# A change to a kernel

A Trainium2 kernel in Tile. Each change is traced through the code before it is run; then its result is given, and at the end why.

## The inputs

From the reference program:

~~~python
D_MODEL = 2048
BATCH = 1
SEQ = 256
DEPTH = 1
DEC_BATCH = 8
DEC_SEQ = 4
PAST_LEN = 2048
PAGE_SIZE = 128
LRU_WIDTH = D_MODEL // 2
LRU_BLOCKS = 8
LRU_BS = LRU_WIDTH // LRU_BLOCKS
LRU_C = 8.0
CONV_W = 4
GLA_HEADS = 4
GLA_DK = D_MODEL // 4 // GLA_HEADS
GLA_DV = D_MODEL // 2 // GLA_HEADS
GLA_RANK = 16
GLA_TAU = 16.0
GLA_CHUNK = 64
MLSTM_HEADS = 4
MLSTM_WIDTH = D_MODEL // 2
MLSTM_DH = MLSTM_WIDTH // MLSTM_HEADS
MLSTM_QKV_BS = 4
MLSTM_NB = MLSTM_WIDTH // MLSTM_QKV_BS
MLSTM_CHUNK = 64
D_FF = 4 * D_MODEL
N_BRANCH = 3
EPS = 1e-6
SPLIT_SIZES = (LRU_WIDTH, GLA_HEADS * GLA_DK, GLA_HEADS * GLA_DK, GLA_HEADS * GLA_DV, GLA_RANK,
               GLA_HEADS * GLA_DV, MLSTM_WIDTH, MLSTM_WIDTH, 2 * MLSTM_HEADS, N_BRANCH * D_MODEL)
D_IN = (LRU_WIDTH + 2 * GLA_HEADS * GLA_DK + 2 * GLA_HEADS * GLA_DV + GLA_RANK
        + 2 * MLSTM_WIDTH + 2 * MLSTM_HEADS + N_BRANCH * D_MODEL)
kernel_name = 'hybrid_rglru_gla_mlstm_decoder_step'
~~~

The reference program's inputs, by name, type and shape:

~~~text
x_prompt: float32 [1, 256, 2048]
x_sample: float32 [8, 4, 2048]
c_prompt: float32 [1, 2048]
c_sample: float32 [8, 2048]
state_lru_h: float32 [1, 8, 1024]
state_lru_conv: float32 [1, 8, 3, 1024]
state_gla: float32 [1, 8, 4, 128, 256]
state_mlstm_C: float32 [1, 8, 4, 256, 256]
state_mlstm_n: float32 [1, 8, 4, 256]
state_mlstm_m: float32 [1, 8, 4]
state_mlstm_conv: float32 [1, 8, 3, 1024]
w_ada: float32 [1, 2048, 12288]
b_ada: float32 [1, 12288]
g_norm1: float32 [1, 2048]
g_norm2: float32 [1, 2048]
w_in: float32 [1, 2048, 12312]
lru_conv_w: float32 [1, 4, 1024]
lru_conv_b: float32 [1, 1024]
lru_w_a: float32 [1, 8, 128, 128]
lru_b_a: float32 [1, 1024]
lru_w_x: float32 [1, 8, 128, 128]
lru_b_x: float32 [1, 1024]
lru_lam: float32 [1, 1024]
gla_w_g2: float32 [1, 16, 512]
gla_b_g: float32 [1, 512]
gla_g_norm: float32 [1, 256]
ml_conv_w: float32 [1, 4, 1024]
ml_conv_b: float32 [1, 1024]
ml_w_q: float32 [1, 256, 4, 4]
ml_w_k: float32 [1, 256, 4, 4]
ml_w_v: float32 [1, 256, 4, 4]
ml_b_if: float32 [1, 8]
ml_g_norm: float32 [1, 256]
w_br_lru: float32 [1, 1024, 2048]
w_br_gla: float32 [1, 1024, 2048]
w_br_ml: float32 [1, 1024, 2048]
w_out: float32 [1, 2048, 2048]
w_ff1: float32 [1, 2048, 8192]
w_ff2: float32 [1, 8192, 2048]
g_final: float32 [2048]
~~~

## The kernel

This version passes the check below. Parts that the changes do not touch are left out, as marked.

~~~python
import math
from contextlib import ExitStack, contextmanager, nullcontext
import concourse.bass as bass
import concourse.tile as tile
from concourse import mybir
from concourse._compat import with_exitstack
F32 = mybir.dt.float32
F32R = mybir.dt.float32r
AF = mybir.ActivationFunctionType
ALU = mybir.AluOpType
AX = mybir.AxisListType
P = 128
D = 2048
KT = D // P
NP = 256
NB = 8
TS = 4
NS = NB * TS
N = NP + NS
EPS = 1e-6
BIG = 3.4028235e38
SH1, SC1, GT1, SH2, SC2, GT2 = range(6)
STAGES = [(0, 1, 0), (1, 2, 2), (2, 4, 4), (4, 8, 8), (8, 12, 16), (12, 16, 24)]
NPRE = 6
CONSTS = [("ident", 128), ("eye", 32), ("seq", 4), ("ends", 8), ("smask", 32), ("slo", 32),
          ("glo", 128), ("causal", 128), ("bdm", 128), ("hsel", 4), ("head", 4), ("half", 2)]
PARAMS = [("bada", 96), ("g1", 16), ("lcw", 32), ("lcb", 8), ("mcw", 32), ("mcb", 8), ("ba", 8), ("bx", 8), ("lam", 8),
# ... lines 28 to 30 left out
def _offsets(spec):
    off, at = {}, 0
    for n, w in spec:
        off[n] = (at, w)
        at += w
    return off, at
COFF, CW = _offsets(CONSTS)
POFF, PW = _offsets(PARAMS)
B_LRU, B_Q, B_GATE, B_MX, B_MO, B_MG = 0, 2, 6, 8, 10, 12
@with_exitstack
def trunk(ctx, tc, io):
    nc = tc.nc
    PSUM = bass.MemoryType.PSUM
    V, S, G, T, Q = nc.vector, nc.scalar, nc.gpsimd, nc.tensor, nc.sync
    cp = ctx.enter_context(tc.tile_pool(name="cp", bufs=1))
    big = ctx.enter_context(tc.tile_pool(name="big", bufs=1))
    wp = ctx.enter_context(tc.tile_pool(name="wp", bufs=3))
    sp = ctx.enter_context(tc.tile_pool(name="sp", bufs=2))
    pm = ctx.enter_context(tc.tile_pool(name="pm", bufs=4, space=PSUM))
    px = ctx.enter_context(tc.tile_pool(name="px", bufs=2, space=PSUM))
    pi = ctx.enter_context(tc.tile_pool(name="pi", bufs=1, space=PSUM))
    pa = ctx.enter_context(tc.tile_pool(name="pa", bufs=1, space=PSUM))
    ring = ctx.enter_context(tc.tile_pool(name="ring", bufs=1))
    ctx.enter_context(tc.manual_schedule(engines={mybir.EngineType.SP}))
    uid = [0]
    def nm(s):
        uid[0] += 1
        return f"{s}_{uid[0]}"
    def slot(i, dt=F32):
        return big.tile([P, 8, N], dt, tag=f"s{i}", name=nm(f"s{i}"))
    def flat(t):
        return t.rearrange("p a n -> p (a n)")
    def misc():
        return px.tile([P, 512], F32, tag="px", name=nm("px"))
    def longp():
        return pi.tile([P, 512], F32, tag="pi", name=nm("pi"))
    def sc(shape, tag, bufs=2):
        return sp.tile(shape, F32, tag=tag, name=nm(tag), bufs=bufs)
    con = cp.tile([P, CW], F32, tag="con", name="con")
    par = cp.tile([P, PW], F32, tag="par", name="par")
    G.dma_start(par[:, 0:112], io["par"][:, 0:112])
    def C(n):
        a, w = COFF[n]
        return con[:, a:a + w]
    def Pm(n):
        a, w = POFF[n]
        return par[:, a:a + w]
    ident, eye = C("ident"), C("eye")
    ones = cp.tile([P, P], F32, tag="ones", name="ones")
    V.memset(ones, 1.0)
    eps = cp.tile([P, 1], F32, tag="eps", name="eps")
    V.memset(eps, EPS)
    def row(n):
        return sp.tile([P, N], F32, tag=f"r_{n}", name=nm("row"), bufs=1)
    def t288(dt=F32):
        return sp.tile([P, N], dt, tag="t288", name=nm("t288"), bufs=5)
    def resets(t, val, one, step):
        G.memset(t, one)
        G.memset(t[:, 0:NP:step], val)
        G.memset(t[:, NP:N:TS], val)
        return t
    def head_bcast(p, r, w=N):
        def f(h):
            T.matmul(p[:, 0:w], ident[:, 32 * h:32 * h + 1].to_broadcast([P, P]), r[:, 0:w], start=True, stop=True)
        return f
    at = {"raw": (None,), "hi": (None,), "lo": (None,), "n": 0}
    bufs = {"raw": 3, "hi": 3, "lo": 3}
    def weight_tile(kind):
        i = at[kind][at["n"] % len(at[kind])]
        dt = F32 if kind == "raw" else F32R
        if i is None:
            return wp.tile([P, 1024], dt, tag=kind, name=nm(kind), bufs=bufs[kind])
        if i == "st":
            return sp.tile([P, 1028], dt, tag="st", name=nm("st"), bufs=2)[:, 0:1024]
        return flat(slot(i, dt))[:, 0:1024]
    def weight_tiles():
        at["n"] += 1
        return [weight_tile(n) for n in ("raw", "hi", "lo")]
    fetched = []
    def fetch(w, blk, g, kg=2, ahead=True):
        with tc.high_priority() if ahead else nullcontext():
            raw, hi, lo = (t.rearrange("p (k m) -> p k m", k=kg) for t in weight_tiles())
            Q.dma_start(raw, w[blk, g].rearrange("p (k m) -> p k m", k=kg))
        return raw, hi, lo, ahead
    def halve(raw, hi, lo, ahead, first=()):
        with (tc.high_priority() if ahead else nullcontext()):
            with ExitStack() as behind:
                for i in pace["hpins"]:
                    behind.enter_context(tc.issue_after(i.ins))
                pace["hi"] = S.activation(hi, raw, AF.Copy)
            with ExitStack() as behind:
                for i in pace["pins"]:
                    behind.enter_context(tc.issue_after(i.ins))
                for k, i in enumerate(first or (None,)):
                    r = slice(k, k + 1) if i else slice(None)
                    with tc.issue_after(i.ins) if i else nullcontext():
                        pace["lo"] = V.tensor_tensor(out=lo[:, r], in0=raw[:, r], in1=hi[:, r].bitcast(F32), op=ALU.subtract)
        return hi, lo
    def stream(*a, behind=None, **ka):
        g = stream_(*a, **ka)
        while True:
            with tc.issue_after(behind.ins) if behind else nullcontext():
                if next(g, g) is g:
                    return
            yield
    def stream_(w, blk, act, kt, evac, g0=0, width=512, ahead=True, k0=0, kg=2, take=None, keep=None, first=()):
        nm_t = width // P
        pss = take or [pm.tile([P, 512], F32, tag="mm", name=nm("mm")) for _ in range(nm_t)]
        for g in range(k0 // kg, kt // kg):
            first_ = first if g == k0 // kg else ()
            hi, lo = halve(*(fetched.pop(0) if fetched else fetch(w, blk, g0 + g, kg, ahead)), first_)
            turns = [(m, kk) for m in range(nm_t) for kk in range(kg)]
            if first_:
                turns = [(m, kk) for kk in range(kg) for m in range(nm_t)]
            for m, kk in turns:
                k = kg * g + kk
                xh, xl = act(k)
                ms = slice(m * P, (m + 1) * P)
                T.matmul(pss[m][:, :N], hi[:, kk, ms], xh, start=k == k0 and not take, stop=False)
                T.matmul(pss[m][:, :N], hi[:, kk, ms], xl, start=False, stop=False)
                pace["last"] = T.matmul(pss[m][:, :N], lo[:, kk, ms], xh, start=False, stop=k == kt - 1 and keep is None)
                if k == kt - 1 and keep is None:
                    with tc.high_priority():
                        evac(m, pss[m][:, :N])
            yield
        if keep is not None:
            keep.extend(pss)
    def fetch_pair(w, blk, k):
        raw, hi, lo = (t.rearrange("p (b m) -> p b m", b=2) for t in weight_tiles())
        for b in range(2):
            Q.dma_start(raw[:, b], w[blk + b, k // 2][:, 512 * (k % 2):512 * (k % 2) + 512])
        return raw, hi, lo
    def halve_pair(raw, hi, lo, b0=0, b1=2, which="hl"):
        with tc.high_priority():
            if "h" in which:
                pace["hi"] = S.activation(hi[:, b0:b1], raw[:, b0:b1], AF.Copy)
            if "l" in which:
                pace["lo"] = V.tensor_tensor(out=lo[:, b0:b1], in0=raw[:, b0:b1], in1=hi[:, b0:b1].bitcast(F32), op=ALU.subtract)
    def stream_pair(got, act, k, turn, evacs, take=None, keep=None):
        raw, hi, lo = got
        xh, xl = act(k)
        for b in turn:
            new = not take
            pss = take or [pm.tile([P, 512], F32, tag="mm", name=nm("mm")) for _ in range(4)]
# ... lines 175 to 189 left out
    def every(p, skip=0):
        pace.update(every=p.split(), n=-skip)
# ... lines 192 to 204 left out
    @contextmanager
    def first_and_last(to):
        bb = tc.nc.cur_bb.bb
        n = len(bb.instructions)
        yield
        for i in list(bb.instructions)[n:]:
            if i.engine == mybir.EngineType.PE:
                to["beside"] = i
    side = []
    def beside(g):
        side.append(g)
        return g
    def finish(g):
        while g in side:
            if next(g, side) is side:
                side.remove(g)
    def halves(a, b):
        return lambda k: a[:, k, :] if k < 8 else b[:, k - 8, :]
# ... lines 223 to 230 left out
    S.activation(th9, ct, AF.Tanh, scale=0.5)
    S.activation(sc([P, 1], "warm", 1), th9[:, 0, 0:1], AF.Sqrt, bias=eps, scale=0.0)
    V.scalar_tensor_tensor(th9, th9, 1.0, ct, ALU.add, ALU.mult)
    silc = cp.tile([P, KT * 9 + 23], F32, tag="silc", name="silc")
    V.memset(silc[:, KT * 9:], 0.0)
    V.tensor_scalar(silc[:, 0:KT * 9].rearrange("p (k c) -> p k c", k=KT), th9, 0.5, None, ALU.mult)
    mod = cp.tile([P, 6, KT, 9], F32, tag="mod", name="mod")
    modf = mod.rearrange("p j k c -> p (j k c)")
    bada = Pm("bada").rearrange("p (j k) -> p j k", j=6)
    def by_feature(ps, h, n):
        t = t288()[:, 0:n]
        V.transpose(t, ps[:, 256 * h:256 * h + n])
        return t.rearrange("p (m c) -> p m c", c=32)
    slots = {"ids": (None,), "n": 1}
    halves_of = {}
    def raw_tile():
        i = slots["ids"][slots["n"] % len(slots["ids"])]
        slots["n"] += 1
        if i is None:
            return [ring.tile([P, 2048], F32, tag="ag", name=nm("ag"))]
        if i in ("xh", "xl"):
            if i not in halves_of:
                halves_of[i] = flat(big.tile([P, KT, N], F32, tag=i, name=nm(i)))[:, 0:4096].rearrange("p (i m) -> p i m", i=2), [0, 1]
# ... lines 254 to 256 left out
        if i == "st":
            return [sp.tile([P, 1028], F32, tag="st", name=nm("st"), bufs=2)[:, 0:1024] for _ in range(2)]
        return [flat(slot(i))[:, 0:2048]]
    def cond_product(name, load, each, cols, finish):
        acc_ = []
        def products(raw, q):
            if not acc_:
                acc_.append(pa.tile([P, 512], F32, tag="pa", name=nm("pa")))
# ... lines 265 to 274 left out
        def end():
            hs = range(-(-cols // 1024))
            for h in hs:
                with tc.high_priority():
                    finish(h, by_feature(acc_[0], h, min(256, cols // 4 - 256 * h)))
        n = KT // each
        for q in range(n):
            def ld(q=q):
                raw = raw_tile()
                load(raw, q)
                return raw
            yield name, ld, lambda raw, q=q: products(raw, q), end if q == n - 1 else None
    def ada_finish(kind, k0=0):
        def finish(h, pv):
            n = pv.shape[1]
            r = slice(k0 + 8 * h, k0 + 8 * h + n)
            o = mod[:, kind, r, :]
            V.tensor_tensor(out=o, in0=pv[:, :, 0:9], in1=bada[:, kind, r].unsqueeze(2).to_broadcast([P, n, 9]), op=ALU.add)
            if kind in (SC1, SC2):
                gg = Pm("g1" if kind == SC1 else "g2")
                V.scalar_tensor_tensor(o, o, 1.0, gg[:, r].unsqueeze(2).to_broadcast([P, n, 9]), ALU.add, ALU.mult)
        return finish
    wada, wad1 = io["wada"], io["wad1"]
    def silu_c(k):
        return silc[:, 9 * k:9 * k + 32]
    def ada(kind):
        def load(raw, k):
            if len(raw) == 2:
                for h in range(2):
                    Q.dma_start(raw[h], wada[kind - GT1, h, k])
            else:
                Q.dma_start(raw[0].rearrange("p (h m) -> p h m", h=2), wada[kind - GT1, :, k].rearrange("h p m -> p h m"))
        return cond_product(kind, load, 1, 2048, ada_finish(kind))
    def first(s):
        k0, k1, u0 = STAGES[s]
        n = k1 - k0
        def load(raw, q):
            w = 2048 // len(raw)
            for h, r in enumerate(raw):
                Q.dma_start(r, wad1[u0 + q, :, w * h:w * h + w])
        def finish(h, pv):
            ada_finish(SC1, k0)(0, pv[:, 0:n])
            ada_finish(SH1, k0)(0, pv[:, n:2 * n])
        return cond_product(f"first{s}", load, 8 // n, 256 * n, finish)
    done = set()
    held = []
    ahead_of = []
    def units():
        for i in range(len(STAGES)):
            yield from first(i)
        for k in (GT1, SH2, SC2, GT2):
            yield from ada(k)
    left = units()
    def load_one():
        u = next(left, None)
        if u:
            held.append((u[0], u[1](), u[2], u[3]))
    def visit(n=99):
        for _ in range(min(n, len(held))):
            name, raw, products, end = held.pop(0)
            products(raw)
            if end:
                end()
                done.add(name)
    def behind_sides():
        return tc.issue_after(pace["beside"]) if pace["beside"] else nullcontext()
    def step(cs):
        for c in cs:
# ... lines 343 to 349 left out
            elif c == "W":
                ws.append(sp.tile([P, 1028], F32, tag="st", name=nm("st"), bufs=2)[:, 0:512].rearrange("p (k c) -> p k c", k=KT))
# ... lines 352 to 359 left out
    def narrow():
        ps = misc()
        for k in range(KT):
            j = k % 4
            T.matmul(ps[32 * j:32 * j + 32, :N], ws[0][:, k], xin(k), start=k < 4, stop=k >= KT - 4, skip_group_check=True)
        S.copy(sm, ps[:, :N])
    def drain(n):
        while n not in done:
            if not held:
                load_one()
            visit()
# ... lines 371 to 385 left out
    lasts = []
    def inv_sqrt(r, src, **ka):
        with tc.high_priority():
            t = t288()
            V.transpose(t, src)
            c = sc([P, N // 32], "rsc", 1)
            S.activation(c, t[:, 0:N:32], AF.Sqrt, **ka)
            V.reciprocal(c, c)
            V.transpose(r.rearrange("p (a b) -> p a b", b=32), c.unsqueeze(2).to_broadcast([P, N // 32, 32]))
        return r
    def rstd_of(ps):
        return inv_sqrt(row("lf"), ps[:, :N], bias=eps, scale=1.0 / D)
    def smp(a):
        return a[..., NP:N].rearrange("p k (b t) -> p k b t", b=NB)
    def modulate_one(k):
        x = (xa, xb)[k // 8][:, k % 8]
        xs = x[:, NP:N].rearrange("p (b t) -> p b t", b=NB)
        for kind, op in ((SC1, ALU.mult), (SH1, ALU.add)):
            V.tensor_tensor(out=xs, in0=xs, in1=mod[:, kind, k, 1:9].unsqueeze(2).to_broadcast([P, NB, TS]), op=op)
        S.activation(xh[:, k, 0:NP], x[:, 0:NP], AF.Identity, bias=mod[:, SH1, k, 0:1], scale=mod[:, SC1, k, 0:1])
        pace["xh"] = S.activation(xh[:, k, NP:N], x[:, NP:N], AF.Copy)
        V.tensor_scalar(x[:, 0:NP], x[:, 0:NP], mod[:, SC1, k, 0:1], mod[:, SH1, k, 0:1], ALU.mult, ALU.add)
        pace["mod"] = V.tensor_tensor(out=xl[:, k], in0=x, in1=xh[:, k].bitcast(F32), op=ALU.subtract)
        return pace["mod"]
    def modulate(k0, k1):
        n = min(2, k1 - k0)
        first = [modulate_one(k) for k in range(k0, k0 + n)]
        for k in range(k0 + n, k1, 2):
            x, r = (xa, xb)[k // 8][:, k % 8:k % 8 + 2], slice(k, k + 2)
            for i in range(2):
                V.tensor_scalar(x[:, i, 0:NP], x[:, i, 0:NP], mod[:, SC1, k + i, 0:1], mod[:, SH1, k + i, 0:1], ALU.mult, ALU.add)
            xs = smp(x)
            for kind, op in ((SC1, ALU.mult), (SH1, ALU.add)):
                V.tensor_tensor(out=xs, in0=xs, in1=mod[:, kind, r, 1:9].unsqueeze(3).to_broadcast([P, 2, NB, TS]), op=op)
            split(xh[:, r, :], xl[:, r, :], x)
        return first
    def split(dst_h, dst_l, src):
        n = src.shape[1]
        step = 2 if len(src.shape) == 3 else n
        for a in range(0, n, step):
            r = slice(a, min(a + step, n))
            pace["xh"] = S.activation(dst_h[:, r], src[:, r], AF.Copy)
            pace["mod"] = V.tensor_tensor(out=dst_l[:, r], in0=src[:, r], in1=dst_h[:, r].bitcast(F32), op=ALU.subtract)
    xh = big.tile([P, KT, N], F32R, tag="xh", name="xh1")
    xl = big.tile([P, KT, N], F32R, tag="xl", name="xl1")
# ... lines 431 to 444 left out
    def normalize(k, n):
        t = (xa, xb)[k // 8][:, k % 8:k % 8 + n, :]
        V.tensor_tensor(out=t, in0=t, in1=rs.unsqueeze(1).to_broadcast([P, n, N]), op=ALU.mult)
    with tc.high_priority():
        normalize(0, 1)
    def act1(k):
        return xh[:, k, :], xl[:, k, :]
    win = io["win"]
    def warm(n):
        with tc.high_priority(), tc.issue_after(pace["prod"].ins):
            ps = misc()
            for _ in range(n):
                T.matmul(ps[:, 0:P], ones, ones, start=True, stop=True)
    def to_slot(dst, base):
        def f(m, p):
            S.copy(dst[:, base + m, :], p)
        return f
    slots.update(ids=(8, 9), n=0)
# ... lines 463 to 465 left out
    slots.update(ids=(4, 5, 6, 7, 3, None, "st"), n=0)
# ... lines 467 to 477 left out
    sm = cp.tile([P, N], F32, tag="sm", name="sm")
    def start_of(j, onv=(0,)):
        _, dst, base = early[j]
        def f(m, p):
            if m in onv:
                pace["adds"].append(V.tensor_copy(dst[:, base + m, :], p))
            else:
                pace["copies"].append(S.copy(dst[:, base + m, :], p))
        return f
    def added_to(j):
        _, dst, base = early[j]
        def f(m, p):
            pace["adds"].append(V.tensor_tensor(out=dst[:, base + m, :], in0=dst[:, base + m, :], in1=p, op=ALU.add))
        return f
    def begin(i, p):
        every(p)
        assert f"first{i}" in done
        with tc.high_priority():
            return modulate(*STAGES[i][0:2])
# ... lines 497 to 569 left out
        S.activation(e, e, AF.Exp, scale=-1.0)
# ... lines 571 to 573 left out
        V.tensor_tensor(out=s, in0=s, in1=e, op=ALU.mult)
        V.tensor_tensor(out=z, in0=s, in1=s, op=ALU.mult)
# ... lines 576 to 579 left out
        V.tensor_tensor(out=a_, in0=a_, in1=s, op=ALU.mult)
# ... lines 581 to 624 left out
        V.tensor_tensor(out=st, in0=aa[:, :, NP:N:TS], in1=Pm("h0").rearrange("p (k b) -> p k b", k=8), op=ALU.mult)
        V.tensor_tensor(out=thi[:, :, NP:N:TS], in0=thi[:, :, NP:N:TS], in1=st, op=ALU.add)
# ... lines 627 to 683 left out
    sg = slot(2)
    def gate_silu(base):
        def f(m, p):
            th = t288()
            pace["gate"] = S.activation(th, p, AF.Tanh, scale=0.5)
            V.scalar_tensor_tensor(sg[:, base + m, :], th, 1.0, p, ALU.add, ALU.mult)
        return f
    every(". L L L L V . .")
    slots.update(ids=("st", None, 7, 6), n=0)
    run(stream(win, B_GATE, act1, KT, gate_silu(0)))
    run(stream(win, B_GATE + 1, act1, KT, gate_silu(4)))
    def softlog(dst, p, bias, tmp):
        S.activation(tmp, p, AF.Abs, bias=bias)
        V.tensor_scalar(dst, p, bias, 0.0, ALU.add, ALU.min)
    def by_sequence(qm, q):
        G.memset(qm, 0.0)
        G.tensor_copy(qm.rearrange("p n (b j) -> p n b j", b=NB)[:, :, :, 0:TS], q)
    def copies(t, lo):
        src = ident.rearrange("p (h x g t) -> p g h x t", h=4, x=4, g=2)
        t = t.rearrange("p (v h i) -> p v h i", v=2, h=4)
        to = t.rearrange("p v h (g x r t) -> p v g r h x t", g=2, x=4, r=4)
        V.memset(t.bitcast(F32), 0.0)
        for r in range(4):
            for g in range(2):
                G.tensor_copy(to[:, int(r in lo), g, r], src[:, g])
        return t
    def by_head(dst, src):
        dst = dst.rearrange("p (h i) -> p h i", h=4)
        V.tensor_tensor(out=dst, in0=src.unsqueeze(1).to_broadcast([P, 4, NS]), in1=C("head").unsqueeze(2).to_broadcast([P, 4, NS]), op=ALU.mult)
        return dst
    def parts(dst, src, reps):
        n, w = dst.shape[1:]
        hi, lo = t288(F32R)[:, 0:w], t288(F32R)[:, 0:w]
        S.copy(hi, src)
        V.tensor_tensor(out=lo, in0=src, in1=hi.bitcast(F32), op=ALU.subtract)
        p = misc()[:, 0:n * w].rearrange("p (h e) -> p h e", h=n)
        for h in range(n):
            T.matmul(p[:, h], reps[:, 0, h], hi, start=True, stop=False)
            T.matmul(p[:, h], reps[:, 1, h], lo, start=False, stop=True)
        S.copy(dst, p)
    K_LO, V_LO = (1, 3), (2, 3)
    def by_half(kp, other):
        for i, t in ((1, other), (0, kp)):
            S.activation(t, kp.bitcast(F32), AF.Copy, scale=C("half")[:, i:i + 1])
        return kp, other
    def spread(vx, v, half):
        for b in range(2 * half, 2 * half + 2):
            S.activation(vx[:, b], v.bitcast(F32), AF.Copy, scale=C("seq")[:, b:b + 1])
    def steps(at):
        for s in range(max(at) + 1):
            for f in at.get(s, ()):
                f()
            yield
    def head_sums(rows, sq):
        p = misc()
        for e in range(2):
            for h in range(4):
                T.matmul(p[32 * h:32 * h + 32, :N], ones[:, 0:32], sq[:, 2 * h + e], start=e == 0, stop=e == 1, skip_group_check=True)
        V.tensor_copy(rows, p[:, :N])
    def scaled_rows(y, z, r, h):
        p = misc()
        head_bcast(p, r)(h)
        a = slice(2 * h, 2 * h + 2)
        V.tensor_tensor(out=z[:, a], in0=z[:, a], in1=p[:, :N].unsqueeze(1).to_broadcast([P, 2, N]), op=ALU.mult)
        split(y[0][:, a], y[1][:, a], z[:, a])
    def gather_tokens(dst, h, o):
        p = misc()
        for e in range(2):
            T.matmul(p[:, NS * e:NS * e + NS], o[:, e * P:(e + 1) * P], eye, start=True, stop=True)
        V.tensor_copy(dst[:, 2 * h:2 * h + 2, NP:N], p[:, 0:2 * NS].rearrange("p (e t) -> p e t", e=2))
    def gla():
        kk_, g_cs, ee = slot(3), slot(4), slot(5)
        wg2 = flat(kk_)[:, 4 * N:4 * N + 512]
        G.dma_start(wg2, io["wg2"])
        rm = resets(row("gc"), 0.0, 1.0, 64)
        bg = Pm("bg")
        yield
        yield
        for h in range(4):
            p = misc()
            T.matmul(p[:, :N], wg2[:, h * P:(h + 1) * P], sm, start=True, stop=True)
            softlog(g_cs[:, h, :], p[:, :N], bg[:, h:h + 1], ee[:, h, :])
            if h % 2:
                yield
        S.activation(ee[:, 0:4], ee[:, 0:4], AF.Exp, scale=-1.0)
        yield
        S.activation(ee[:, 0:4], ee[:, 0:4], AF.Ln, bias=1.0)
        V.tensor_tensor(out=g_cs[:, 0:4], in0=g_cs[:, 0:4], in1=ee[:, 0:4], op=ALU.subtract)
        yield
        for h in range(4):
# ... lines 774 to 777 left out
        TAU = 1.0 / 16
        S.activation(ee[:, 0:4], cs, AF.Exp, scale=TAU)
        d_ = g_cs[:, 0:4, :]
        csp, dp = (a[:, :, 0:NP].rearrange("p h (c l) -> p h c l", c=4) for a in (cs, d_))
        V.tensor_tensor(out=dp, in0=csp[:, :, :, 63:64].to_broadcast([P, 4, 4, 64]), in1=csp, op=ALU.subtract)
        css, ds_ = smp(cs), smp(d_)
        V.tensor_tensor(out=ds_, in0=css[:, :, :, 3:4].to_broadcast([P, 4, NB, TS]), in1=css, op=ALU.subtract)
        yield
        S.activation(ee[:, 4:8], cs, AF.Exp, scale=-TAU)
# ... lines 787 to 792 left out
        S.activation(d_, d_, AF.Exp, scale=TAU)
        kd = kk_[:, 0:4, :]
        V.tensor_tensor(out=kd, in0=ke, in1=d_, op=ALU.mult)
        yield
        V.tensor_tensor(out=ke, in0=ke, in1=ee[:, 4:8], op=ALU.mult)
        vtf = flat(slot(4))
        vt = vtf[:, 0:2048].rearrange("p (t e) -> p t e", t=2)
        for t in range(2):
            for q in range(2):
                p = misc()
                for i in range(4):
                    T.transpose(p[:, i * P:(i + 1) * P], vv[:, 4 * q + i, t * P:(t + 1) * P], ident)
                S.copy(vt[:, t, 512 * q:512 * q + 512], p)
            yield
        vs = sc([P, 257], "vs", 1)
        p = misc()
        for h in range(4):
            for e in range(2):
                T.matmul(p[32 * h:32 * h + 32, e * P:(e + 1) * P], vv[:, 2 * h + e, NP:N], ident, start=True, stop=True)
        S.copy(vs[:, 0:256], p[:, 0:256])
        ks = sc([P, P], "gks", 1)
        p = misc()
# ... lines 815 to 852 left out
        for h in range(5):
            if h < 4:
                st = sp.tile([P, 1028], F32, tag="st", name=nm("st"), bufs=2)[:, 0:1024].rearrange("p (c e) -> p c e", c=4)
# ... lines 856 to 883 left out
        kps = kp, kv[:, 1536:2048].rearrange("p (h d) -> p h d", h=4)
        v2 = flat(slot(4, F32R))[:, 0:2048]
        kr, vr = copies(v2[:, 0:1024], K_LO), copies(v2[:, 1024:2048], V_LO)
        yield
        sums = bb[:, 0:N]
        vx2 = v2.rearrange("p (i b e) -> p i b e", i=2, b=4)
        s8 = flat(slot(8))
        gn = sc([P, 2], "gn5", 1)
        V.tensor_scalar(gn, Pm("gn"), 0.5, None, ALU.mult)
        y = []
        tiles, vxs, pos = {}, {}, {}
        def first():
            parts(kp, ks, kr)
            parts(vp[:, 0:2], vs[:, 0:256], vr)
        def second():
            parts(vp[:, 2:4], vs[:, 0:256], vr[:, :, 2:4])
            by_half(*kps)
        def load(n):
            i = n % 4
            tiles[n] = sp.tile([P, 1028], F32, tag="st", name=nm("st"), bufs=2) if i < 2 else s8[:, 1028 * (i - 2):1028 * (i - 1)]
            G.dma_start(tiles[n][:, 0:1024], io["gla"][n])
        def values(h, half):
            vxs[h] = vx2[:, h % 2]
            spread(vxs[h], vp[:, h], half)
        def pair(h):
# ... lines 909 to 915 left out
            T.matmul(po[0:32, 0:256], asb[:, h], vs[:, 0:256], start=False, stop=True, skip_group_check=True)
            for q, s4 in enumerate(s4s):
                update(h, q, s4)
            pos[h] = sc([P, 257], "os", 1)
            S.copy(pos[h][:, 0:256], po[:, 0:256])
        def update(h, q, s4):
            n = 2 * h + q
            for i in range(2):
                pu = misc().rearrange("p (j e) -> p j e", j=2)
                for j in range(2):
                    T.matmul(pu[:, j], kps[j][:, h, :], vxs[h][:, 2 * q + i, :], start=True, stop=True)
                for j in range(2):
                    b = 4 * q + 2 * i + j
                    s = s4[:, 2 * i + j, :]
                    V.scalar_tensor_tensor(s, s, dec[:, h, 4 + b:5 + b], pu[:, j], ALU.mult, ALU.add)
            G.dma_start(io["o_gla_s"][n], tiles[n][:, 0:1024])
        def squares(h):
            a = slice(2 * h, 2 * h + 2)
            for e in range(2):
                g = sg[:, 2 * h + e, :]
                V.scalar_tensor_tensor(g, oT[:, 2 * h + e, :], gn[:, e:e + 1], g, ALU.mult, ALU.mult)
            S.activation(oT[:, a], oT[:, a], AF.Square)
        def result(h):
            if h == 0:
                y.extend([slot(8, F32R), slot(3, F32R)])
            scaled_rows(y, sg, sums, h)
        at = {}
        def do(s, f, *a):
            at.setdefault(s, []).append(lambda: f(*a))
        do(0, first)
        do(1, second)
        for n in range(4):
            do(n // 2, load, n)
        do(1, values, 0, 0)
        do(2, values, 0, 1)
        for h in range(4):
            do(4 + 4 * h, pair, h)
            if h < 2:
                do(7 + 4 * h, load, 2 * h + 4)
                do(7 + 4 * h, load, 2 * h + 5)
        for h in range(1, 4):
            do(4 * h, values, h, 0)
            do(4 * h + 2, values, h, 1)
        for h in range(4):
            do(4 * h + 6, lambda h: gather_tokens(oT, h, pos[h]), h)
            do(4 * h + 7, squares, h)
            do(22 + h, result, h)
        do(20, head_sums, sums, oT)
        do(21, lambda: inv_sqrt(sums, sums, bias=eps, scale=1.0 / 256))
        yield from steps(at)
        ygla.extend(y)
    visit()
    acc = (slot(6), slot(7))
    mrg, ygla, yml, gla_ = [], [], [], []
    def merge(br, y, w):
        for b in range(4):
            if br == 0 and b == 2:
                visit()
                slots.update(ids=(None,), n=0)
                every(". L V . . .")
            if br == 0:
                gt = acc[b // 2][:, 4 * (b % 2):4 * (b % 2) + 4, :]
            elif br == 1:
                gt = ring.tile([P, 2048], F32, tag="ag", name=nm("ag"))[:, 0:4 * N].rearrange("p (k n) -> p k n", k=4)
            else:
                gt = slot(4)[:, 0:4, :]
            run(stream(win, B_MG + 4 * br + b, act1, KT, lambda m, p: S.activation(gt[:, m, :], p, AF.Tanh, scale=0.5)))
            if br == 0 and b == 0:
                finish(lru_)
                gla_.append(beside(gla()))
            if br == 1 and b == 0:
                finish(gla_[0])
# ... lines 988 to 990 left out
            def ev(m, p):
# ... lines 992 to 999 left out
                if br == 2:
                    h, l = mrg[k // 8][:, k % 8, :], mrg[2 + k // 8][:, k % 8, :]
                    S.activation(h, a, AF.Copy, scale=0.5)
                    V.scalar_tensor_tensor(l, a, 0.5, h.bitcast(F32), ALU.mult, ALU.subtract)
            run(stream(w, b, lambda k: (y[0][:, k, :], y[1][:, k, :]), 8, ev))
    slots.update(ids=(None, 7), n=0)
    every(". L L V . .")
# ... lines 1007 to 1010 left out
    def gates():
        lf, gc, ar, mr, rt = (row(n) for n in ("lf", "gc", "ar", "mr", "rt"))
        one, big_ = resets(row("rr"), 0.0, 1.0, NP), None
        def gate_rows(i):
            p = misc()
            sel = t288()[:, 0:P]
            G.tensor_copy(sel.rearrange("p (h i) -> p h i", h=4), eye[:, i:8:2].unsqueeze(2).to_broadcast([P, 4, 32]))
            T.matmul(p[:, :N], sel, sm, start=True, stop=True)
            return p
        pf = gate_rows(1)
        softlog(lf, pf[:, :N], Pm("bf"), rt)
        pI = gate_rows(0)
        V.tensor_scalar(ar, pI[:, :N], Pm("bi"), None, ALU.add)
        yield
        S.activation(rt, rt, AF.Exp, scale=-1.0)
        S.activation(rt, rt, AF.Ln, bias=1.0)
        yield
        V.tensor_tensor(out=lf, in0=lf, in1=rt, op=ALU.subtract)
        V.tensor_tensor_scan(gc, one, lf, 0.0, ALU.mult, ALU.add)
        yield
        V.tensor_tensor(out=ar, in0=ar, in1=gc, op=ALU.subtract)
# ... lines 1032 to 1035 left out
        V.tensor_tensor(out=rt[:, NP:N:TS], in0=ar[:, NP:N:TS], in1=m0, op=ALU.max)
# ... lines 1037 to 1039 left out
        V.tensor_tensor(out=gm, in0=gc, in1=mr, op=ALU.add)
# ... lines 1041 to 1046 left out
        S.activation(xr, gm, AF.Exp, scale=-1.0)
        V.tensor_scalar(rt[:, 0:NP], ar[:, 0:NP], mr[:, NP - 1:NP], None, ALU.subtract)
        def bt(a):
            return a.rearrange("p (b t) -> p b t", b=NB)
        mrs = bt(mr[:, NP:N])
        V.tensor_tensor(out=bt(rt[:, NP:N]), in0=bt(ar[:, NP:N]), in1=mrs[:, :, 3:4].to_broadcast([P, NB, TS]), op=ALU.subtract)
# ... lines 1053 to 1056 left out
        V.tensor_tensor(out=bt(srow[:, 2, :]), in0=m0.unsqueeze(2).to_broadcast([P, NB, TS]), in1=mrs, op=ALU.subtract)
# ... lines 1058 to 1062 left out
        V.tensor_tensor(out=srow[:, 0:2], in0=srow[:, 0:2], in1=eye.unsqueeze(1).to_broadcast([P, 2, NS]), op=ALU.mult)
        scol = sc([P, 2], "scol", 1)
        V.tensor_reduce(out=scol, in_=srow[:, 0:2], axis=AX.X, op=ALU.add)
        csm = sc([P, 4, NB], "csm", 1)
        V.tensor_tensor(out=csm, in0=csr.unsqueeze(1).to_broadcast([P, 4, NB]), in1=C("hsel").unsqueeze(2).to_broadcast([P, 4, NB]), op=ALU.mult)
# ... lines 1068 to 1078 left out
        gates_.update(mr=mr, xr=xr, srow=srow, scol=scol, csb=csb, col=col)
# ... lines 1080 to 1084 left out
    def mlstm():
# ... lines 1086 to 1088 left out
        def bd(dst, w, scale):
            ws = sc([P, 8, 4], "bdw", 1)
            V.tensor_scalar(ws, w.rearrange("p (n d) -> p n d", n=8), scale, None, ALU.mult)
            for n in range(8):
                G.tensor_tensor(out=dst[:, n * P:(n + 1) * P].rearrange("p (g d) -> p g d", g=32),
                                in0=ws[:, n, :].unsqueeze(1).to_broadcast([P, 32, 4]), in1=bdm, op=ALU.mult)
# ... lines 1095 to 1099 left out
        V.tensor_tensor(out=w4, in0=Pm("wk4").rearrange("p (n c d) -> p n c d", n=8, c=4),
                        in1=Pm("wq").rearrange("p (n d) -> p n d", n=8).unsqueeze(2).to_broadcast([P, 8, 4, 4]), op=ALU.mult)
        V.tensor_reduce(out=wqk, in_=w4, axis=AX.X, op=ALU.add)
# ... lines 1103 to 1111 left out
        mr, xr, srow, scol, csb, col = (gates_[n] for n in ("mr", "xr", "srow", "scol", "csb", "col"))
# ... lines 1113 to 1126 left out
        for h in range(4):
            for e in range(2):
                n = 2 * h + e
                T.matmul(p[32 * h:32 * h + 32, e * P:(e + 1) * P], mx[:, n, NP:N], bdv[:, n * P:(n + 1) * P], start=True, stop=True)
        S.copy(vs[:, 0:256], p[:, 0:256])
        ks = sc([P, 256], "mks", 1)
        p = misc()
# ... lines 1134 to 1154 left out
        for n in range(8):
            p = misc()
            T.matmul(p[:, :N], bdv[:, n * P:(n + 1) * P], mc[:, n, :], start=True, stop=True)
            S.copy(tf[:, n, :], p[:, :N])
            if n % 2:
                yield
        qs = e0[:, 2048:2304].rearrange("p (n i) -> p n i", n=8)
        p = misc()
        for n in range(8):
            T.matmul(p[:, n * NS:n * NS + NS], bdq[:, n * P:(n + 1) * P], mc[:, n, NP:N], start=True, stop=True)
        S.copy(qs, p[:, 0:256].rearrange("p (n i) -> p n i", n=8))
        p = misc()
        for h in range(4):
            head_bcast(p[:, NS * h:NS * h + NS], srow[:, 2, :], NS)(h)
        q4 = qs.rearrange("p (h e) i -> p h e i", h=4)
        V.tensor_tensor(out=q4, in0=q4, in1=p[:, 0:4 * NS].rearrange("p (h i) -> p h i", h=4).unsqueeze(2).to_broadcast([P, 4, 2, NS]), op=ALU.mult)
        psb = sc([P, NS], "asb", 1)
        V.tensor_scalar(psb, mr[:, NP:N], scol[:, 0:1], 0.0, ALU.subtract, ALU.max)
        S.activation(psb, psb, AF.Exp, scale=-1.0)
        V.tensor_tensor(out=psb, in0=psb, in1=C("smask"), op=ALU.mult)
        yield
        p = misc()
        for h in range(4):
            for e in range(2):
                n = 2 * h + e
                T.matmul(p[32 * h:32 * h + 32, 0:NS], mc[:, n, NP:N], tf[:, n, NP:N], start=e == 0, stop=e == 1)
        V.tensor_tensor(out=psb, in0=psb, in1=p[:, 0:NS], op=ALU.mult)
        psb = by_head(sc([P, P], "gks", 1), psb)
        nT = slot(0)
        den = row("lf")
        cst = None
        ws = {}
        for h in range(4):
            p = misc()
            head_bcast(p, mr, NP)(h)
            w0, w1 = ws[h] = [e0[:, 384 * h + a:384 * h + b] for a, b in ((0, 256), (256, 384))]
            for t, w in ((0, w0), (1, w1)):
                V.tensor_scalar(w, p[:, t * P:256], col[:, t, h:h + 1], 0.0, ALU.subtract, ALU.max)
                S.activation(w, w, AF.Exp, scale=-1.0)
                V.tensor_tensor(out=w[:, 0:P], in0=w[:, 0:P], in1=C("causal"), op=ALU.mult)
            p = misc()
            for e in range(2):
                n = 2 * h + e
                T.matmul(p[:, 0:256], mc[:, n, 0:P], tf[:, n, 0:NP], start=e == 0, stop=e == 1)
            for e in range(2):
                n = 2 * h + e
                T.matmul(p[:, 256:384], mc[:, n, P:NP], tf[:, n, P:NP], start=e == 0, stop=e == 1)
            V.tensor_tensor(out=w0, in0=w0, in1=p[:, 0:256], op=ALU.mult)
            V.tensor_tensor(out=w1, in0=w1, in1=p[:, 256:384], op=ALU.mult)
            yield
            if h % 2 == 0:
                cst = sp.tile([P, 1028], F32, tag="st", name=nm("st"), bufs=2)
            for d in range(2):
# ... lines 1208 to 1210 left out
                o = ((h % 2) * 2 + d) * 257
                S.copy(cst[:, o:o + 257], p[:, 0:257])
            if h % 2 == 1:
                G.dma_start(io["o_C_p"][h // 2], cst)
            yield
            p = misc()
            for e in range(2):
                for t in range(2):
                    c0 = e * 256 + t * P
                    T.matmul(p[:, c0:e * 256 + 256], vt[:, t, h, e * P:(e + 1) * P], (w0, w1)[t],
                             start=t == 0, stop=t == 1, skip_group_check=True)
            S.copy(nT[:, 2 * h:2 * h + 2, 0:NP], p.rearrange("p (e i) -> p e i", e=2))
            if h == 3:
                p = misc()
# ... lines 1225 to 1239 left out
        V.tensor_scalar(mn, Pm("mn"), 0.5, None, ALU.mult)
        sums = row("rr")
        tiles, vxs, pos, sqs, stores = {}, {}, {}, [], []
        v2 = flat(slot(2, F32R))
        vx = v2[:, 0:1024].rearrange("p (b e) -> p b e", b=4)
        kps = kp, v2[:, 1024:2048].rearrange("p (h d) -> p h d", h=4)
        kr, vr = copies(v2[:, 0:1024], K_LO), copies(v2[:, 1024:2048], V_LO)
        yield
        def part(dst, src, i, reps):
            parts(dst[:, 2 * i:2 * i + 2], src, reps[:, :, 2 * i:2 * i + 2])
        def ends():
            p = misc()[:, 0:64].rearrange("p (h d b) -> p h d b", h=4, d=2)
            for h in range(4):
                for d in range(2):
                    T.matmul(p[:, h, d], kp[:, h, d * P:(d + 1) * P], vn, start=True, stop=True)
            V.tensor_copy(pnb, p)
        def load(n):
            i = n % 4
            tiles[n] = sp.tile([P, 1028], F32, tag="st", name=nm("st"), bufs=2) if i < 2 else s9[:, 1028 * (i - 2):1028 * (i - 1)]
            with tc.issue_after(stores[n // 2 * 2 - 3].ins) if n >= 4 else nullcontext():
                G.dma_start(tiles[n], io["mC"][n])
        def values(h, half):
            vxs[h] = vx
            spread(vx, vp[:, h], half)
# ... lines 1264 to 1283 left out
        def update(n, s4):
            h, q = n // 4, n % 4
            for i in range(2):
# ... lines 1287 to 1294 left out
                V.scalar_tensor_tensor(s, s, csb[:, h, b:b + 1], pnb[:, h, :, b], ALU.mult, ALU.add)
            stores.append(G.dma_start(io["o_C_s"][n], tiles[n]))
        def gather(h):
            gather_tokens(nT, h, pos[h])
            rd = sc([P, NS], "rd", 1)
            V.tensor_scalar(rd, eye, pos[h][:, 256:257], None, ALU.mult)
            p = misc()
            T.matmul(p[:, 0:NS], ones, rd, start=True, stop=True)
            r = slice(32 * h, 32 * h + 32)
            V.tensor_copy(den[r, NP:N], p[r, 0:NS])
        def squares(h):
            if not sqs:
                sqs.append(slot(4))
            a = slice(2 * h, 2 * h + 2)
            S.activation(sqs[0][:, a], nT[:, a], AF.Square)
            for e in range(2):
                o = nT[:, 2 * h + e, :]
                V.tensor_scalar(o, o, mn[:, e:e + 1], None, ALU.mult)
        at = {}
        def do(s, f, *a):
            at.setdefault(s, []).append(lambda: f(*a))
        def when(n):
            return 5 + n // 2 * 3 + 2 * (n >= 10) + (n >= 14)
# ... lines 1318 to 1325 left out
        for n in range(16):
            if n % 2 == 0:
                do(when(n), pair, n)
            do(n + 1 if n < 4 else when(n - 4) + 2, load, n)
        for h in range(1, 4):
            do(when(4 * h - 4) + 2, values, h, 0)
            do(when(4 * h - 2) + 2, values, h, 1)
        for h in range(4):
            e = when(4 * h + 3)
            do(e + 1, gather, h)
            do(e + 2, squares, h)
        def last():
            S.activation(den, den, AF.Abs)
            V.tensor_tensor(out=den, in0=den, in1=xr, op=ALU.max)
            V.scalar_tensor_tensor(den, den, EPS, den, ALU.mult, ALU.mult)
        do(e + 2, last)
        do(e + 3, lambda: head_sums(sums, sqs[0]))
        do(e + 4, lambda: V.scalar_tensor_tensor(sums, sums, 1.0 / 256, den, ALU.mult, ALU.add))
        do(e + 4, lambda: inv_sqrt(sums, sums))
        yield from steps(at)
        while not mos:
            yield
        mo = mos[0]
        y = slot(8, F32R), slot(9, F32R)
        for h in range(4):
            a = slice(2 * h, 2 * h + 2)
            V.scalar_tensor_tensor(nT[:, a], mo[:, a], 1.0, nT[:, a], ALU.add, ALU.mult)
            scaled_rows(y, nT, sums, h)
            yield
        yml.extend(y)
    mos = []
    ml_ = beside(mlstm())
    merge(1, ygla, io["wbg"])
    slots.update(ids=(None, 8), n=0)
    every("L L . V . . .", skip=5)
    mo = slot(3)
    for b in range(2):
        def ev_mo(m, p, b=b):
            S.activation(mo[:, 4 * b + m, :], p, AF.Tanh, scale=0.5)
        run(stream(win, B_MO + b, act1, KT, ev_mo))
    mos.append(mo)
    visit()
    slots.update(ids=(None, "st", 5), n=0)
    every(". L L L V . .", skip=6)
    merge(2, yml, io["wbm"])
    visit()
    slots.update(ids=(None, "st", 8, 9, "xh", "xh", "xl", "xl", "xh", "xh", None, "st", 8, 9), n=0)
# ... lines 1373 to 1376 left out
    pss = longp()
    ssum = row("gc")
    def act_m(k):
        return mrg[k // 8][:, k % 8, :], mrg[2 + k // 8][:, k % 8, :]
    def resid(x, z, kind, k):
        V.scalar_tensor_tensor(x[:, 0:NP], z[:, 0:NP], mod[:, kind, k, 0:1], x[:, 0:NP], ALU.mult, ALU.add)
        t = sc([P, NS], "rs_t", 2)
        bc = [P, NB, TS]
        V.tensor_tensor(out=t.rearrange("p (b t) -> p b t", b=NB), in0=z[:, NP:N].rearrange("p (b t) -> p b t", b=NB),
                        in1=mod[:, kind, k, 1:9].unsqueeze(2).to_broadcast(bc), op=ALU.mult)
        V.tensor_tensor(out=x[:, NP:N], in0=x[:, NP:N], in1=t, op=ALU.add)
    xf = (slot(6), slot(7))
    def scaled(b):
        x, f = (t[b // 2][:, 4 * (b % 2):4 * (b % 2) + 4, :] for t in (x2, xf))
        for i in range(4):
            G.tensor_scalar(f[:, i, 0:NP], x[:, i, 0:NP], mod[:, SC2, 4 * b + i, 0:1], None, ALU.mult)
        G.tensor_tensor(out=smp(f), in0=smp(x), in1=mod[:, SC2, 4 * b:4 * b + 4, 1:9].unsqueeze(3).to_broadcast([P, 4, NB, TS]), op=ALU.mult)
    for b in range(4):
        def ev_o(m, p, b=b):
# ... lines 1396 to 1398 left out
            if k == KT - 1:
                with tc.high_priority(), tc.issue_after(pace["last"].ins):
                    visit(4)
                with tc.issue_after(pace["prod"].ins):
                    sumsq(pss, x, k, ssum)
                with tc.high_priority(), tc.issue_after(pace["sum"].ins):
                    visit()
            else:
# ... lines 1407 to 1417 left out
    xh2 = big.tile([P, KT, N], F32R, tag="xh", name="xh2")
    xl2 = big.tile([P, KT, N], F32R, tag="xl", name="xl2")
    with tc.high_priority():
        for k in range(KT):
            f = row(("ar", "mr")[k % 2])
            E = V if k < 2 else G
# ... lines 1424 to 1433 left out
    def ff1(hb):
        hh, hl = slot(hb % 2, F32R), slot(2 + hb % 2, F32R)
        for b in range(2):
            def ev(m, p, b=b):
                r = t288()
                S.activation(r, p, AF.Relu)
                G.tensor_tensor(out=r, in0=r, in1=r, op=ALU.mult)
                i = 4 * b + m
                split(hh[:, i, :], hl[:, i, :], r)
            run(stream(io["wf1"], 2 * hb + b, ahead=hb + b > 0, act=lambda k: (xh2[:, k, :], xl2[:, k, :]), kt=KT, evac=ev))
        return hh, hl
# ... lines 1445 to 1464 left out
    at.update(raw=(None, None, 8))
    slots.update(ids=(9, None, "st"), n=0)
# ... lines 1467 to 1487 left out
OUTS = {"o_y": (P, KT, N), "o_lh": (P, 8, 9), "o_lconv": (P, 8, 27), "o_mconv": (P, 8, 27), "o_gla_p": (P, 4, 256),
# ... lines 1489 to 1511 left out
def kernel(**inputs):
# ... lines 1513 to 1515 left out
    I = {k: np.asarray(v) for k, v in inputs.items()}
    def pack(w, width=512):
        k, m = w.shape
        n = 1024 // width
        return np.ascontiguousarray(w.reshape(k // (n * P), n, P, m // width, width).transpose(3, 0, 2, 1, 4)).reshape(
            m // width, k // (n * P), P, 1024)
    def fm(v):
        v = v.reshape(v.shape[:-1] + (-1, P))
        return np.moveaxis(np.moveaxis(v, -1, 0), -1, 1)
    def flat(v):
        return v.reshape(v.shape[0], -1)
# ... lines 1527 to 1532 left out
    c = np.concatenate([I["c_prompt"], I["c_sample"]], 0)
    def rows(v):
        return np.repeat(np.moveaxis(v, -1, 0), 32, 0).reshape(P, -1)
    bif = I["ml_b_if"][0]
# ... lines 1537 to 1554 left out
    arrays = {
        "lst": np.ascontiguousarray(flat(fm(I["state_lru_conv"][0]))), "mst": np.ascontiguousarray(flat(fm(I["state_mlstm_conv"][0]))),
        "wg2": np.tile(np.pad(I["gla_w_g2"][0], ((8, 8), (0, 0))), (4, 1)),
# ... lines 1558 to 1567 left out
    for n, a in arrays.items():
        io[n] = nc.dram_tensor(n, a.shape, F32, kind="ExternalInput").ap()
    for n, s in OUTS.items():
        io[n] = nc.dram_tensor(n, s, F32, kind="ExternalOutput").ap()
# ... lines 1572 to 1576 left out
    def convs(o):
        o = o.transpose(2, 1, 0).reshape(27, 1024)
        return o[0:3].reshape(1, 1, 3, 1024), o[3:].reshape(1, NB, 3, 1024)
# ... lines 1580 to 1583 left out
    cp = r["o_C_p"].reshape(2, P, 2, 2, 257).transpose(0, 2, 3, 1, 4).reshape(1, 1, 4, 256, 257)
# ... lines 1585 to 1591 left out
~~~

## The check

Each version is built for the chip and then run in the instruction-level simulator with its race detector on. The run must end, and the outputs must be finite and agree with the reference within bounds. A version can fail by a data race, a semaphore race, a deadlock, NaN or inf, wrong values, a read of memory that it has not written, or a refusal by the build. The simulator fills memory that was never written with NaN and refuses most reads of bytes that still belong to an earlier tile. Tile gives a tile its slot at its first write; tiles of one tag take their slots in the order in which the code first writes them, while other ready work may be reordered; a deadlock over slots is found when the kernel is built. The race detector takes semaphore waits and drains, with what follows from them, as order. Queue order serves between TensorE's matmuls and transposes, except in the row-tile case below; on another engine it does not order a compute instruction's write after an earlier compute instruction's read, whatever the distance. It also counts as data races, when nothing orders them, two engines on one PSUM bank and 32-partition quadrant, reads included; two matmuls from different row tiles of one tiling mode into one bank and quadrant; and two Pool instructions in which different Q7 cores both read or both write the same 16 partitions, the cores being counted from each operand's start partition. A wait on an engine's compute instruction covers its earlier compute instructions. Most reads of SBUF or PSUM bytes last written under another tensor's name are refused, padding included.

## Change 1, to the kernel above

~~~diff
--- before.py
+++ after.py
@@ -92,6 +92,16 @@
     def head_bcast(p, r, w=N):
         def f(h):
             T.matmul(p[:, 0:w], ident[:, 32 * h:32 * h + 1].to_broadcast([P, P]), r[:, 0:w], start=True, stop=True)
+        return f
+    heads_ = cp.tile([P, 4], F32R, tag="heads", name="heads")
+    def head_rows(r, to, w=N):
+        hi, lo = (to[:, a:a + w] for a in (0, w)) if to is not None else (sp.tile([P, N], F32R, tag=f"r_{n}", name=nm("row"), bufs=1)[:, 0:w] for n in ("ar", "rt"))
+        with tc.high_priority():
+            S.copy(hi, r[:, 0:w])
+            V.tensor_tensor(out=lo, in0=r[:, 0:w], in1=hi.bitcast(F32), op=ALU.subtract)
+        def f(p, h):
+            for i, a in enumerate((hi, lo)):
+                T.matmul(p[:, 0:w], heads_[:, h:h + 1].to_broadcast([P, P]), a, start=i == 0, stop=i == 1)
         return f
     at = {"raw": (None,), "hi": (None,), "lo": (None,), "n": 0}
     bufs = {"raw": 3, "hi": 3, "lo": 3}
@@ -742,7 +752,7 @@
         V.tensor_copy(rows, p[:, :N])
     def scaled_rows(y, z, r, h):
         p = misc()
-        head_bcast(p, r)(h)
+        r(p, h)
         a = slice(2 * h, 2 * h + 2)
         V.tensor_tensor(out=z[:, a], in0=z[:, a], in1=p[:, :N].unsqueeze(1).to_broadcast([P, 2, N]), op=ALU.mult)
         split(y[0][:, a], y[1][:, a], z[:, a])
@@ -752,6 +762,7 @@
             T.matmul(p[:, NS * e:NS * e + NS], o[:, e * P:(e + 1) * P], eye, start=True, stop=True)
         V.tensor_copy(dst[:, 2 * h:2 * h + 2, NP:N], p[:, 0:2 * NS].rearrange("p (e t) -> p e t", e=2))
     def gla():
+        V.tensor_copy(heads_, ident[:, 0:P:32])
         kk_, g_cs, ee = slot(3), slot(4), slot(5)
         wg2 = flat(kk_)[:, 4 * N:4 * N + 512]
         G.dma_start(wg2, io["wg2"])
@@ -938,7 +949,7 @@
         def result(h):
             if h == 0:
                 y.extend([slot(8, F32R), slot(3, F32R)])
-            scaled_rows(y, sg, sums, h)
+            scaled_rows(y, sg, rows[0], h)
         at = {}
         def do(s, f, *a):
             at.setdefault(s, []).append(lambda: f(*a))
@@ -961,7 +972,8 @@
             do(4 * h + 7, squares, h)
             do(22 + h, result, h)
         do(20, head_sums, sums, oT)
-        do(21, lambda: inv_sqrt(sums, sums, bias=eps, scale=1.0 / 256))
+        rows = []
+        do(21, lambda: rows.append(head_rows(inv_sqrt(sums, sums, bias=eps, scale=1.0 / 256), v2)))
         yield from steps(at)
         ygla.extend(y)
     visit()
@@ -1181,12 +1193,13 @@
         V.tensor_tensor(out=psb, in0=psb, in1=p[:, 0:NS], op=ALU.mult)
         psb = by_head(sc([P, P], "gks", 1), psb)
         nT = slot(0)
+        mrows = head_rows(mr, None, NP)
         den = row("lf")
         cst = None
         ws = {}
         for h in range(4):
             p = misc()
-            head_bcast(p, mr, NP)(h)
+            mrows(p, h)
             w0, w1 = ws[h] = [e0[:, 384 * h + a:384 * h + b] for a, b in ((0, 256), (256, 384))]
             for t, w in ((0, w0), (1, w1)):
                 V.tensor_scalar(w, p[:, t * P:256], col[:, t, h:h + 1], 0.0, ALU.subtract, ALU.max)
@@ -1341,7 +1354,8 @@
         do(e + 2, last)
         do(e + 3, lambda: head_sums(sums, sqs[0]))
         do(e + 4, lambda: V.scalar_tensor_tensor(sums, sums, 1.0 / 256, den, ALU.mult, ALU.add))
-        do(e + 4, lambda: inv_sqrt(sums, sums))
+        rows = []
+        do(e + 4, lambda: rows.append(head_rows(inv_sqrt(sums, sums), v2)))
         yield from steps(at)
         while not mos:
             yield
@@ -1350,7 +1364,7 @@
         for h in range(4):
             a = slice(2 * h, 2 * h + 2)
             V.scalar_tensor_tensor(nT[:, a], mo[:, a], 1.0, nT[:, a], ALU.add, ALU.mult)
-            scaled_rows(y, nT, sums, h)
+            scaled_rows(y, nT, rows[0], h)
             yield
         yml.extend(y)
     mos = []
~~~

### Trace

1. Hunks in order.
   - A new `cp` tile `heads_`, [P, 4] F32R, tag "heads", 16 bytes per partition plus padding. A new `head_rows(r, to, w)` gives two F32R operands `hi` and `lo`, either slices of `to` or new `sp` tiles under tags `r_ar` and `r_rt`. It returns `f(p, h)`, which issues two matmuls.
   - `scaled_rows` calls `r(p, h)` in place of `head_bcast(p, r)(h)`.
   - `gla` begins with `V.tensor_copy(heads_, ident[:, 0:P:32])`.
   - `gla`: `result` passes `rows[0]`; step 21 builds it with `to=v2` (tag s4).
   - `mlstm`: `mrows = head_rows(mr, None, NP)` comes before `den = row("lf")`, and the loop calls `mrows(p, h)`.
   - `mlstm` tail: `rows` is built at step e + 4 with `to=v2` (tag s2) and read in the final loop.

2. `heads_`: who writes it, and before which read? `ident[:, 0:P:32]` takes columns 0, 32, 64 and 96, so it is four wide and matches the tile. Column h is a one-hot vector at partition 32h, as `ident[:, 32*h:32*h+1]` was. The write is the first statement of the `gla` body and runs at the generator's first `next`. The first reader in code order is `result(0)` at step 22 of `gla`. `mrows` is in `mlstm`, whose generator is created after `merge(0, ...)` returns, and `gla` is put beside during that merge at b == 0. Even if the sides advance in turn, `gla` has been in the list longest. `finish(gla_[0])` follows the first stream of `merge(1, ...)`. The scheduling inside `run` is left out. For `mrows` to precede the write, `gla` would need to get no step during three streams while `mlstm` ran as far as `mrows`. Nothing printed shows such an order.

3. Python details. In `hi, lo = (gen) if to is not None else (gen)` each generator gives two items. With `to` given, a runs over 0 and w, so for w = 288 the slices are 0:288 and 288:576 of a 2048-wide view. With `None`, each tile is [P, 288] and sliced to 0:256. `result` is defined before `rows = []`, but it is a closure over a local of `gla`, called only inside `steps(at)`, after the assignment. The append runs at step 21 and the first read at 22. `inv_sqrt` returns `r`, so `sums` reaches `head_rows`. In `mlstm` the append is at e + 4 and the read follows `yield from steps(at)`. Names close.

4. Operand legality. Both matmul inputs are F32R: `heads_` through a zero-step broadcast to [P, P], and `hi`/`lo` unit-step. The removed call also used a zero-step stationary operand, though in F32. Does F32R change that? The Trainium skill states no rule against a zero-step stationary operand; its column-step range for fast weight load (-1023 to 1024) includes 0. Producers write in F32R: `V.tensor_copy` into `heads_`, `S.copy(hi, ...)`, and `V.tensor_tensor` into `lo`, the same way `parts` makes its operands. The moving width is 288 or 256, under 512, so one bank holds the output. `hi.bitcast(F32)` is read by VectorE with `r`; both are in SBUF and start at partition 0, so no quadrants differ. Some residual doubt stays on the broadcast F32R weight.

5. PSUM. `p = misc()` is a whole bank. The first matmul has start=True, the second start=False and stop=True, on the same 128 partitions and columns. TensorE matmuls complete in program order, and both use full K = 128, so one row tile. The group adds hi and lo of row 32h onto every partition. No other group is open in that bank.

6. Values. The one-hot weight is exact, so the sum is hi[32h] + lo[32h]. hi is r rounded to F32R and lo the rounded remainder, the same split that carries every weight in `stream_`. For `mr` the result goes into `w = max(p - col, 0)` and an Exp with scale -1; a residue of a hi/lo split is small there. Could another partition inject NaN through 0 × NaN? `sums` is written by `head_sums` on four 32-partition strips, all 128 partitions, then overwritten through `inv_sqrt`. `mr` comes from `gate_rows`, whose matmul with `sel` fills all 128 partitions. The old matmul already multiplied those same rows by zero, on the same bytes.

7. `v2` in `gla`: is s4 still needed as `vx2` when step 21 overwrites columns 0:576? `vx2` is a view of `v2`; block i = 0 covers 0:1024. The values for h = 0 and 2 use block 0, and those for h = 3 use block 1. `pair(h)` runs at 4 + 4h, last at 16, with `update` inside it. `kr`/`vr` are consumed at steps 0 and 1. So step 21 comes after every old reader in code order, and the name is the same tile, so Tile orders the write against those matmul reads. Every read column, 0:288 and 288:576, is written first.

8. Lifetime of s4 grows from step 16 to step 25. Could a later `slot(4)` be first written in code before step 25? Printed users are `sqs.append(slot(4))` and `gt = slot(4)` at br == 2. `squares(0)` runs at when(3) + 2 = 5 + 3 + 2 = 10 of `mlstm`'s own steps, after all its head loops, and so far beyond the first stream of `merge(1, ...)`, after which `finish(gla_[0])` leaves no step of `gla`. Raw-tile ids in those phases are `(None,)`, `(None, 7)` and `(None, 8)`: no 4. Lines 1086–1088 and 1113–1126 of `mlstm` are left out and may take slots; before the latter stands the unpacking of `gates_`, which needs `gates` complete. Not settled on the page, but no printed line conflicts.

9. `v2` in `mlstm` (s2). `vx` is 0:1024, `kps[1]` is 1024:2048. The last `pair` is n = 14 at when(14) = 5 + 21 + 2 + 1 = 29, and e = when(15) = 29, so head_rows runs at 33. `values(3, 1)` is at when(10) + 2 = 24. Thus 0:576 is dead by 33. The view then lives through the last `scaled_rows`. The next printed `slot(2)` is in `ff1`; `mrg` is created in unseen lines of `merge`, but it is written in `ev` at br == 2, which itself reads `yml`, filled after that last use.

10. Tags `r_ar` and `r_rt`, bufs 1. The earlier holders are `ar` and `rt` from `gates`. Do any live views remain? `gates_` exports mr, xr, srow, scol, csb and col. `xr` is written before `rt[:, 0:NP]` and `rt[:, NP:N]` are fully rewritten and before `ar` is last read, so it is neither. `scol` and `csm` are `sc` tiles; `srow` and `col` are allocated in unseen lines, with three-index shapes unlike a [P, N] row. If `col` were a view of `rt`, the new tile could not get its slot before the loop's reads of `col`, a deadlock; the shape `col[:, t, h:h+1]` makes a separate tile likelier. The next printed `row("ar")` is in the `xh2` loop, much later.

11. `high_priority` around the split: `hi` is written on ScalarE, `lo` on VectorE after it; Tile sees the dependency on `r`, `hi` and the slot release. Code order per tag is unchanged. Space: `heads_` costs one padded small tile; the row tags keep their maximum size. A total cannot be formed.

12. Weighing: no printed line gives a fault. The riskiest new access is the reuse of `r_ar`/`r_rt` inside `mlstm`, closed for `xr` by the rewrites of `rt`, and the longer s4 life, closed at the latest by `finish(gla_[0])`. What remains is unseen slot use, which would appear as a deadlock at build. The forecast is a pass.

Verdict before the run: it passes the check (chance of passing: 75 in 100).

### Result

The version passed the check. It also gave the right result on a Trainium2 chip.

## Why change 1 passed

A near version deadlocked:

~~~text
DeadlockException: Deadlock detected!
Tile row_774_5547 (needed by I-5549, InstTensorCopy from kernel.py::100) is waiting for a slot of tag 'r_ar' of pool 'sp' (bufs=1); all of that tag's slots are held by row_749_5374.
Tile s5_1017_7310 (needed by I-7311, InstMemset from kernel.py::709) is waiting for a slot of tag 's5' of pool 'big' (bufs=1); all of that tag's slots are held by s5_836_5987.
Tile s2_856_6215 (needed by I-6218, InstTensorTensor from kernel.py::1105) is waiting for a slot of tag 's2' of pool 'big' (bufs=1); all of that tag's slots are held by s2_361_2569.
[cut]
~~~

From that version to this one:

~~~diff
--- before.py
+++ after.py
@@ -95,6 +95,6 @@
         return f
     heads_ = cp.tile([P, 4], F32R, tag="heads", name="heads")
-    def head_rows(r, w=N):
-        hi, lo = (sp.tile([P, N], F32R, tag=f"r_{n}", name=nm("row"), bufs=1)[:, 0:w] for n in ("ar", "rt"))
+    def head_rows(r, to, w=N):
+        hi, lo = (to[:, a:a + w] for a in (0, w)) if to is not None else (sp.tile([P, N], F32R, tag=f"r_{n}", name=nm("row"), bufs=1)[:, 0:w] for n in ("ar", "rt"))
         with tc.high_priority():
             S.copy(hi, r[:, 0:w])
@@ -974,5 +974,5 @@
         do(20, head_sums, sums, oT)
         rows = []
-        do(21, lambda: rows.append(head_rows(inv_sqrt(sums, sums, bias=eps, scale=1.0 / 256))))
+        do(21, lambda: rows.append(head_rows(inv_sqrt(sums, sums, bias=eps, scale=1.0 / 256), v2)))
         yield from steps(at)
         ygla.extend(y)
@@ -1194,5 +1194,5 @@
         psb = by_head(sc([P, P], "gks", 1), psb)
         nT = slot(0)
-        mrows = head_rows(mr, NP)
+        mrows = head_rows(mr, None, NP)
         den = row("lf")
         cst = None
@@ -1356,5 +1356,5 @@
         do(e + 4, lambda: V.scalar_tensor_tensor(sums, sums, 1.0 / 256, den, ALU.mult, ALU.add))
         rows = []
-        do(e + 4, lambda: rows.append(head_rows(inv_sqrt(sums, sums))))
+        do(e + 4, lambda: rows.append(head_rows(inv_sqrt(sums, sums), v2)))
         yield from steps(at)
         while not mos:
~~~

The riskiest choice is where step 21 of `gla` puts the two halves of `sums`. The near version took new tiles of tags `r_ar` and `r_rt` there. Its message has `row_774_5547`, needed by the copy at `kernel.py::100` (`S.copy(hi, r[:, 0:w])`), waiting for `r_ar` with `bufs=1`, held by `row_749_5374`.

Name 774 comes before `s2_856_6215`, which `mlstm` needs ahead of its own `mrows`, so the waiting call is `gla`'s. The holder is likely the `ar` row of `gates`, running beside `gla`. Why it could not be released is not printed.

Passing `v2` removes that request. The halves go to columns 0:288 and 288:576 of a tile `gla` already owns. Its last printed use as `vx2` is `update`, inside `pair(3)` at step 16, before step 21. `gla` ends at the latest at `finish(gla_[0])` inside `merge(1, ...)`.

The `mlstm` tail does the same with its own `v2`. Only `mrows = head_rows(mr, None, NP)` still takes the two row tags. It follows the unpacking of `gates_`, filled late in `gates`. That one slot must be freed before a successor's first write comes from the slot rule in the check's text and the message.

The trace in hindsight. Step 7 decided it: the reused `v2` is dead by step 21.

Step 2 is false in "no step during three streams": `merge(0, ...)` prints seven after `beside(gla())`, one product stream for b = 0 and two each for b = 1 to 3.

Step 3 is false in "of a 2048-wide view" for `mlstm`, where `flat(slot(2, F32R))` is 8 × 288 = 2304 wide.

Step 10 asked about `r_ar` only for `mlstm`; the overlap of `gates` with `gla` that likely broke the near version was not seen. Steps 8 and 10 rested partly on left-out lines. The result settles the doubts about the broadcast F32R weight and about `col`.

To carry over. When a helper takes single-buffer tags inside generators that run beside each other, check for each call who may still hold the tag; where scratch is moved into an owned tile, check that its last old reader comes earlier.
